# A change to a kernel

A Trainium2 kernel in Tile. Each change is traced through the code before it is run; then its result is given, and at the end why.

## The inputs

From the reference program:

~~~python
D_MODEL = 1024
BATCH = 1
SEQ = 256
DEPTH = 2
CTX_LEN = 256
GRID_W = 64
ATT_HEADS = 8
ATT_KV_HEADS = 2
ATT_GROUP = ATT_HEADS // ATT_KV_HEADS
ATT_HEAD_DIM = 64
WINDOW = 128
ATT_BLOCK = 128
BAND_SIDE = WINDOW // ATT_BLOCK
ROPE_BASE = 10000.0
ML_HEADS = 4
ML_DK = 64
ML_DV = 128
ML_CONV_W = 3
HG_HEADS = 4
HG_DK = 64
HG_DV = 128
CHUNK = 64
D_FF = ((8 * D_MODEL // 3 + 127) // 128) * 128
N_BRANCH = 3
N_SUB = 3
N_MOD = 3 * N_SUB
EPS = 1e-6
ATT_Q = ATT_HEADS * ATT_HEAD_DIM
ATT_KV = ATT_KV_HEADS * ATT_HEAD_DIM
ML_QK = ML_HEADS * ML_DK
ML_V = ML_HEADS * ML_DV
HG_K = HG_HEADS * HG_DK
HG_V = HG_HEADS * HG_DV
COLUMN_SIZES = (ATT_Q, ATT_KV, ATT_KV,
                ML_QK, ML_QK, ML_V, ML_V, 2 * ML_HEADS, 2 * ML_HEADS,
                HG_K, HG_K, HG_K, HG_V, HG_V,
                N_BRANCH * D_MODEL)
D_IN = sum(COLUMN_SIZES)
kernel_name = "hybrid_swa_mlstm_hgrn2_diffusion_block"
_drawn_inputs = setup_inputs
def setup_inputs(seed: int = 0) -> dict:
    key = jax.random.key(seed)
    ks = jax.random.split(key, 24)
    f32 = jnp.float32
    def nrm(k, shape, scale):
        return jax.random.normal(k, shape, f32) * scale
    return {
        "x": nrm(ks[0], (BATCH, SEQ, D_MODEL), 1.0),
        "c": nrm(ks[1], (BATCH, D_MODEL), 1.0),
        "ctx": nrm(ks[2], (BATCH, CTX_LEN, D_MODEL), 1.0),
        "c_ctx": nrm(ks[3], (D_MODEL,), 1.0),
        "w_ada": nrm(ks[4], (DEPTH, D_MODEL, N_MOD * D_MODEL), 0.5 * D_MODEL ** -0.5),
        "b_ada": nrm(ks[5], (DEPTH, N_MOD * D_MODEL), 0.02),
        "norm_pre": 1.0 + nrm(ks[6], (DEPTH, N_SUB, D_MODEL), 0.02),
        "norm_post": 1.0 + nrm(ks[7], (DEPTH, N_SUB, D_MODEL), 0.02),
        "ffn_w1": nrm(ks[8], (DEPTH, 2, D_MODEL, D_FF), D_MODEL ** -0.5),
        "ffn_w3": nrm(ks[9], (DEPTH, 2, D_MODEL, D_FF), D_MODEL ** -0.5),
        "ffn_w2": nrm(ks[10], (DEPTH, 2, D_FF, D_MODEL), D_FF ** -0.5),
        "w_in": nrm(ks[11], (DEPTH, D_MODEL, D_IN), D_MODEL ** -0.5),
        "att_sink": nrm(ks[12], (DEPTH, ATT_HEADS), 0.5),
        "ml_conv": nrm(ks[13], (DEPTH, ML_CONV_W, 2 * ML_QK), ML_CONV_W ** -0.5),
        "ml_f_bias": jnp.linspace(3.0, 6.0, ML_HEADS, dtype=f32) + nrm(ks[14], (DEPTH, 2, ML_HEADS), 0.1),
        "ml_norm": 1.0 + nrm(ks[15], (DEPTH, ML_V), 0.02),
        "hg_lb_logits": nrm(ks[16], (DEPTH, HG_K), 0.1),
        "hg_norm": 1.0 + nrm(ks[17], (DEPTH, HG_V), 0.02),
        "w_branch_att": nrm(ks[18], (DEPTH, ATT_Q, D_MODEL), ATT_Q ** -0.5),
        "w_branch_ml": nrm(ks[19], (DEPTH, ML_V, D_MODEL), ML_V ** -0.5),
        "w_branch_hg": nrm(ks[20], (DEPTH, HG_V, D_MODEL), HG_V ** -0.5),
        "w_out": nrm(ks[21], (DEPTH, D_MODEL, D_MODEL), D_MODEL ** -0.5),
    }
def setup_inputs(seed=0):
    import zlib
    import numpy as np
    out = dict(_drawn_inputs(seed))
    spreads = {}
    factors = {'norm_pre': 3.966,
     'norm_post': 5.436,
     'att_sink': 8.0,
     'ml_norm': 8.0,
     'hg_lb_logits': 8.0,
     'hg_norm': 8.0}
    for name, (base, spread) in spreads.items():
        noise = np.random.default_rng([zlib.crc32(name.encode()), seed]).standard_normal(out[name].shape)
        drawn = base * np.exp(spread * noise) if base else spread * noise
        out[name] = __import__('jax').numpy.asarray(drawn.astype(out[name].dtype))
    for name, factor in factors.items():
        out[name] = (out[name] * factor).astype(out[name].dtype)
    return out
~~~

## The kernel

This version passes the check below. Parts that the changes do not touch are left out, as marked.

~~~python
from contextlib import ExitStack, nullcontext
import numpy as np
import concourse.bacc as bacc
import concourse.bass as bass
import concourse.tile as tile
from concourse import mybir
from concourse.bass_utils import run_bass_kernel_spmd
F32 = mybir.dt.float32
F32R = mybir.dt.float32r
I32 = mybir.dt.int32
U8 = mybir.dt.uint8
AF = mybir.ActivationFunctionType
ALU = mybir.AluOpType
AX = mybir.AxisListType
PSUM = bass.MemoryType.PSUM
D = 1024
KD = 8
LX = 256
LC = 256
T = LC + LX
DFF = 2816
KF = DFF // 128
DEPTH = 2
EPS = 1e-6
GRID_W = 64
ROPE_BASE = 10000.0
OFF_AQ, OFF_AK, OFF_MQ, OFF_MV, OFF_MO = 0, 512, 768, 1280, 1792
OFF_GATE, OFF_HQ, OFF_HF, OFF_HI, OFF_HG, OFF_BR = 2304, 2320, 2576, 3088, 3600, 4112
C_ID, C_SEL, C_M = 0, 128, 130
NCONST = 386
R_MLN, R_HGN, R_CONV = 0, 8, 16
XS = (256, 512, 0)
CS = (0, 256, 1)
NSLAB = 30
NCAR = 17
NRAW, NHI = 3, 4
ACC, BX, MX = 3, 2, 3
FIN = ((16, 8), (16, 0), (16, 0), (0, 0))
MIXB = ((0, 8), (0, 0))
PU = 2
def consts():
    cf = np.zeros((128, NCONST), np.float32)
    i = np.arange(128)
    cf[:, C_ID:C_ID + 128] = np.eye(128)
    cf[:, C_M:C_M + 128] = np.where(i[None, :] <= i[:, None], 0.0, -1e30)
    cf[:, C_M + 128:C_M + 256] = np.where(i[None, :] >= i[:, None], 0.0, -1e30)
    for s in range(2):
        cf[:, C_SEL + s] = (i % 32 == s)
    rows = LX // GRID_W
    row = np.repeat(np.arange(rows, dtype=np.float32), GRID_W)
    col = np.tile(np.arange(GRID_W, dtype=np.float32), rows)
    inv = (np.float32(ROPE_BASE) ** (-np.arange(16, dtype=np.float32) / np.float32(16))).astype(np.float32)
    dp = i % 64
    pos = np.where((dp < 32)[:, None], row[None, :], col[None, :]).astype(np.float32)
    ang = (pos * inv[dp % 16][:, None]).astype(np.float32)
    sgn = np.where(dp % 32 < 16, -1.0, 1.0)[:, None]
    cos = np.cos(ang.astype(np.float64)).astype(np.float32)
    sin = (np.sin(ang.astype(np.float64)) * sgn).astype(np.float32)
    rope = np.stack([cos * np.float32(0.125), sin * np.float32(0.125), cos, sin], axis=1).astype(np.float32)
    lv = np.zeros((128, 7, 128), np.float32)
    for n in range(7):
        h = 1 << n
        lv[:, n, :] = (i[:, None] // (2 * h) == i[None, :] // (2 * h)) & (i[:, None] // h != i[None, :] // h)
    return cf, lv, rope
def body(tc, I, out, dbg=None):
    nc = tc.nc
    with tc.tile_pool(name="cst", bufs=1) as cst, \
            tc.tile_pool(name="slab", bufs=NSLAB) as slabp, \
            tc.tile_pool(name="tmp", bufs=4) as tmpp, \
            tc.tile_pool(name="sm", bufs=8) as smp, \
            tc.tile_pool(name="stg", bufs=3) as stg, \
            tc.tile_pool(name="acc", bufs=ACC, space=PSUM) as accp, \
            tc.tile_pool(name="bx", bufs=BX, space=PSUM) as bxp, \
            tc.tile_pool(name="mx", bufs=MX, space=PSUM) as mxp:
        cnt = [0]
        def nm(p):
            cnt[0] += 1
            return f"{p}{cnt[0]}"
        def slab(dt=F32, shape=(128, 2, 512)):
            return slabp.tile(list(shape), dt, name=nm("s"), tag="s")
        def tmp(shape=(128, 512)):
            return tmpp.tile(list(shape), F32, name=nm("t"), tag="t")
        def tmb(shape=(128, 512)):
            return tmpp.tile(list(shape), F32, name=nm("u"), tag="u")
        def small(shape, dt=F32):
            return smp.tile(list(shape), dt, name=nm("m"), tag="m")
        def acc(shape=(128, 512)):
            return accp.tile(list(shape), F32, name=nm("a"), tag="a")
        def bx(shape=(128, 512)):
            return bxp.tile(list(shape), F32, name=nm("b"), tag="b")
        def mx(shape=(128, 512)):
            return mxp.tile(list(shape), F32, name=nm("x"), tag="x")
        def four():
            n = min(ACC, 4)
            return [acc() for _ in range(n)] + [bx() for _ in range(4 - n)]
        def mark(label):
            if dbg is not None:
                dbg.append((label, nc.cur_bb.bb.instructions[-1].name))
        def cap(t, p0, np_, base, dims):
            v = t[p0:p0 + np_]
            return bass.AP(v.tensor, v.offset + base, [list(v.ap[0])] + [list(d) for d in dims])
        mm = nc.tensor.matmul
        V = nc.vector
        S = nc.scalar
        G = nc.gpsimd
        cf = cst.tile([128, C_M], F32, name="cf")
        nc.sync.dma_start(cf, I["cf"][:, 0:C_M])
        idr = cst.tile([128, 128], F32R, name="idr")
        idr2 = cst.tile([128, 64], F32R, name="idr2")
        mkr = cst.tile([128, 2, 128], F32R, name="mkr")
        lvm = cst.tile([128, 7, 128], U8, name="lvm")
        ident = cf[:, C_ID:C_ID + 128]
        ones = cst.tile([128, 1], F32, name="ones")
        V.memset(ones, 1.0)
        one1 = ones[:, 0:1]
        XT = cst.tile([128, KD, T], F32, name="XT")
        mods = [cst.tile([128, 72, 2], F32, name=f"mod{l}") for l in range(DEPTH)]
        nsink = cst.tile([128, DEPTH, 8], F32, name="nsink")
        fbias = cst.tile([128, DEPTH], F32, name="fbias")
        sc = cst.tile([128, KD, 32], F32, name="sc")
        lbc = cst.tile([128, 2, 2], F32, name="lbc")
        par = {}
        def rows(parts, dma):
            t = tmp((128, 128))
            for r0, n, src in parts:
                dma(t[r0:r0 + n], src)
            return t
        def rows_to_cols(parts, n, name, dma):
            return cols(rows(parts, dma), n, name)
        def cols(t, n, name):
            ps = mx((128, n))
            nc.tensor.transpose(ps, t[:n, :], ident[:n, :n])
            c = cst.tile([128, n], F32, name=name)
            V.tensor_copy(c, ps)
            return c
# ... lines 136 to 175 left out
        def load_tokens():
            tiles = []
            for src in (I["ctx"][0, 0:128], I["ctx"][0, 128:256], I["x"][0, 0:128], I["x"][0, 128:256]):
                t = slab(shape=(128, 1024))
                nc.sync.dma_start(t, src)
                tiles.append(t)
            return tiles
        def token_columns(b, t, ssq):
            S.activation(squares, t, AF.Square, accum_out=ssq[:, b:b + 1])
            for q in range(2):
                ps = (bx if q else acc)()
                for i in range(4):
                    nc.tensor.transpose(ps[:, 128 * i:128 * i + 128], t[:, 512 * q + 128 * i:512 * q + 128 * i + 128], ident)
                V.tensor_copy(XT[:, 4 * q:4 * q + 4, 128 * b:128 * b + 128], ps.rearrange("p (i t) -> p i t", i=4))
        def raw_load(src, nk, t=None):
            if t is None:
                t = stg.tile([128, 4, 256], F32, name=nm("raw"), tag="raw", bufs=NRAW)
            nc.sync.dma_start(t[:, :nk], src.rearrange("(k p) c -> p k c", p=128))
            return t
        def unit_load(src, nk):
            return [(raw_load(src[128 * b:128 * min(b + 4, nk)], min(4, nk - b)), min(4, nk - b)) for b in range(0, nk, 4)]
        def unit_split(raws, hold=False, eng=None):
            res = []
            for raw, n in raws:
                if hold:
                    hi, lo = slab(F32R, (128, 4, 256)), slab(F32R, (128, 4, 256))
                else:
                    hi = stg.tile([128, 4, 256], F32R, name=nm("wh"), tag="wh", bufs=NHI)
                    lo = stg.tile([128, 4, 256], F32R, name=nm("wl"), tag="wl", bufs=NHI)
                S.copy(hi[:, :n], raw[:, :n])
                (eng or V).tensor_tensor(lo[:, :n], raw[:, :n], hi[:, :n].bitcast(F32), op=ALU.subtract)
                res += [(hi[:, i], lo[:, i]) for i in range(n)]
            return res
        def unit(src, nk, hold=False, eng=None):
            res = []
            for b in range(0, nk, 4):
                n = min(4, nk - b)
                res += unit_split(unit_load(src[128 * b:128 * (b + n)], n), hold, eng)
            return res
        def mm3(ps, w, c0, h, a, b, first, last):
            n = len(w)
            for i in range(n):
                hi, lo = w[i]
# ... lines 219 to 222 left out
            return end.ins
        def mod_load(l, u, own):
            return [raw_load(I["w_ada"][l, 512 * i:512 * i + 512, 256 * u:256 * u + 256], 4,
                             slab(shape=(128, 4, 256)) if own else None) for i in range(2)]
        late = []
        def settle():
            while late:
                late.pop(0)()
        def mod_mm(l, u, raw, copy, defer=False):
            bank = mx()
            ps = bank[:, 0:256]
            for k in range(KD):
                j = 32 * (k % 4)
                mm(ps[j:j + 32, :], sc[:, k, :], raw[k // 4][:, k % 4, :], start=k < 4, stop=k >= 4, tile_position=(0, j))
            sb = tmp((128, 256))
            copy(sb, ps)
            def rest():
                p2 = bank[:, 256:260].rearrange("p (i s) -> p i s", i=2)
                for i in range(2):
                    mm(p2[:, i, :], sb[:, 128 * i:128 * i + 128], cf[:, C_SEL:C_SEL + 2], start=True, stop=True)
                V.tensor_tensor(mods[l][:, 2 * u:2 * u + 2, :], p2, par[f"b{l}"][:, 2 * u:2 * u + 2, None].to_broadcast([128, 2, 2]),
                                op=ALU.add)
            if defer:
                late.append(rest)
            else:
                rest()
        batch = []
        def mod_acc(l, u, raw):
            if len(batch) % 2 == 0:
                pair = slab()
            else:
                pair = batch[-1][2]
            batch.append((l, u, pair))
            for s in range(2):
                t = pair[:, (len(batch) - 1) % 2, 256 * s:256 * s + 256]
                for k in range(KD):
                    w, c = raw[k // 4][:, k % 4, :], sc[:, k, s:s + 1]
                    if k == 0:
                        V.tensor_scalar(t, w, c, None, op0=ALU.mult)
                    else:
                        V.scalar_tensor_tensor(t, w, c, t, op0=ALU.mult, op1=ALU.add)
            if len(batch) < 4:
                return
            items = batch[:]
            batch.clear()
            def sums():
                bank = mx()
                for j in range(4):
                    mm(bank[32 * j:32 * j + 32, :], one1.to_broadcast([128, 32]), items[j][2][:, j % 2, :], start=True, stop=True,
                       tile_position=(0, 32 * j))
                sb = tmp()
                S.copy(sb, bank)
                def rest():
                    p2 = mx((128, 2, 2, 128))
                    for s in range(2):
                        for i in range(2):
                            nc.tensor.transpose(p2[:, s, i, :], sb[:, 256 * s + 128 * i:256 * s + 128 * i + 128], ident)
                    for j, (l, u, _) in enumerate(items):
                        V.tensor_tensor(mods[l][:, 2 * u:2 * u + 2, :], p2[:, :, :, 32 * j].rearrange("p s i -> p i s"),
                                        par[f"b{l}"][:, 2 * u:2 * u + 2, None].to_broadcast([128, 2, 2]), op=ALU.add)
                late.append(rest)
            late.append(sums)
        def gvec(name, r0, n):
            return par[name][:, r0:r0 + n, None].to_broadcast([128, n, 2])
        def pre_cols(l, j, d0, n):
            settle()
            A = small((128, n, 2))
            V.scalar_tensor_tensor(A, mods[l][:, 24 * j + 8 + d0:24 * j + 8 + d0 + n, :], 1.0, gvec("pre", 8 * (3 * l + j) + d0, n),
                                   op0=ALU.add, op1=ALU.mult)
            return A
        def post_cols(l, j, w):
            settle()
            g = small((128, 8, 2))
            V.scalar_tensor_tensor(g, mods[l][:, 24 * j + 16:24 * j + 24, :], w, gvec("post", 8 * (3 * l + j), 8),
                                   op0=ALU.mult, op1=ALU.mult)
            return g
# ... lines 299 to 314 left out
        def row_bcast(y, j0, nb, ps):
            for b in range(nb):
                mm(ps[:, 128 * b:128 * b + 128], y[:, j0 + b:j0 + b + 1].to_broadcast([128, 128]), ident, start=True, stop=True)
        def col_sums(ps, j0, sq, nb, first, last):
            for b in range(nb):
                mm(ps[:, j0 + b:j0 + b + 1], sq[:, 128 * b:128 * b + 128], one1, start=first and b == 0, stop=last and b == nb - 1)
        class Pre:
            def __init__(self, l, j):
                self.l, self.j = l, j
                self.h = [None] * KD
                self.A = None
            def scaled(self, d, A, st, r):
                lo, hi, s = st
                u = tmp((128, 256))
                V.scalar_tensor_tensor(u, XT[:, d, lo:hi], A[:, s:s + 1], r, op0=ALU.mult, op1=ALU.mult)
                return d, st, u
            def split(self, d, st, u):
                lo, hi, s = st
                if self.h[d] is None:
                    self.h[d] = slab(F32R)
                h, B = self.h[d], mods[self.l][:, 24 * self.j + d, s:s + 1]
                ia = S.activation(h[:, 0, lo:hi], u, AF.Identity, bias=B, scale=1.0)
                iv = V.scalar_tensor_tensor(h[:, 1, lo:hi], u, B, h[:, 0, lo:hi].bitcast(F32), op0=ALU.add, op1=ALU.subtract)
                self.end = ia.ins, iv.ins
            def chunk(self, d, A, st, r):
                self.split(*self.scaled(d, A, st, r))
            def run(self, st, r):
                if self.A is None:
                    self.A = pre_cols(self.l, self.j, 0, KD)
                for d in range(KD):
                    self.chunk(d, self.A[:, d, :], st, r)
        def square_sum(dst, a, b, eng):
            S.activation(dst[:, a:b], XT[:, 0, a:b], AF.Square)
            for d in range(1, KD):
                q = tmp()
                S.activation(q[:, a:b], XT[:, d, a:b], AF.Square)
                eng.tensor_tensor(dst[:, a:b], dst[:, a:b], q[:, a:b], op=ALU.add)
        post_done, post_x = [], []
        class Post:
            def __init__(self, l, j, w, streams, follow=True):
                self.next = follow
                self.mk = (l, j, w)
                self.streams = streams
                self.cs, self.sb = {}, {}
            def begin(self, y, st):
                self.y = y
                self.aY, self.aG, self.aX, self.SX = st
                a, b = self.streams[0][0], self.streams[-1][1]
                if self.next:
                    square_sum(self.SX, a, b, G)
                R = smp.tile([128, KD, 2, 3], F32, name=nm("R"), tag="R", bufs=2)
                g = post_cols(*self.mk)
                V.memset(R[:, :, :, 0:1], 1.0)
                V.tensor_copy(R[:, :, :, 2], g)
                V.tensor_tensor(R[:, :, :, 1], g, g, op=ALU.mult)
                self.R = R
            def chunk(self, d, ps, sts):
                R = self.R
                y = self.y(d)
                a, b = sts[0][0], sts[-1][1]
                def scaled():
                    for lo, hi, s in sts:
                        S.activation(y[:, lo:hi], ps[:, lo:hi], AF.Copy, scale=R[:, d, s, 2:3])
                if d < 6:
                    scaled()
                    qy = self.aY if d == 0 else tmb()
                    S.activation(qy[:, a:b], ps[:, a:b], AF.Square)
                    acc2 = [(self.aY, qy, V)]
                    if self.next:
                        qg, qx = (self.aG, self.aX) if d == 0 else (tmp(), tmb())
                        for lo, hi, s in sts:
                            S.activation(qg[:, lo:hi], ps[:, lo:hi], AF.Square, scale=R[:, d, s, 2:3])
                        V.tensor_tensor(qx[:, a:b], XT[:, d, a:b], y[:, a:b], op=ALU.mult)
                        acc2 += [(self.aG, qg, G), (self.aX, qx, G)]
                    if d:
                        for acc_, q, e in acc2:
                            e.tensor_tensor(acc_[:, a:b], acc_[:, a:b], q[:, a:b], op=ALU.add)
                    return
                for lo, hi, s in sts:
                    qy = tmp((128, 256))
                    ia = S.activation(qy, ps[:, lo:hi], AF.Square)
                    if self.next:
                        qx = tmb((128, 256))
                        iv = V.tensor_tensor(qx, ps[:, lo:hi], XT[:, d, lo:hi], op=ALU.mult)
                        if d == 7:
                            post_done[:] = ia.ins, iv.ins
                    nq = 2 if self.next else 1
                    cs = self.cs[s]
                    for t in range(2):
                        tk = slice(128 * t, 128 * t + 128)
                        end = d == 7 and t == 1
                        mm(cs[:, t, 0:nq], qy[:, tk], R[:, d, s, 0:nq], start=False, stop=end and not self.next)
                        if self.next:
                            mm(cs[:, t, 2:3], qx[:, tk], R[:, d, s, 2:3], start=False, stop=end)
                scaled()
            def presum(self, sts):
                for lo, hi, s in sts:
                    cs = self.cs[s] = mx((128, 2, 4))
                    if not self.next:
                        for t in range(2):
                            mm(cs[:, t, 0:1], self.aY[:, lo + 128 * t:lo + 128 * t + 128], one1, start=t == 0, stop=False)
                        continue
                    rows = mx((128, 256))
                    for j, q in enumerate((self.aY, self.aG, self.aX, self.SX)):
                        mm(rows[32 * j:32 * j + 32, :], one1.to_broadcast([128, 32]), q[:, lo:hi], start=True, stop=True,
                           tile_position=(0, 32 * j))
                    sb = tmp((128, 256))
                    S.copy(sb, rows)
                    self.sb[s] = sb
            def presum2(self, sts):
                for _, _, s in sts:
                    for t in range(2 if self.next else 0):
                        mm(self.cs[s][:, t, :], self.sb[s][:, 128 * t:128 * t + 128], cap(cf, 0, 128, C_ID, [[32, 4]]), start=t == 0,
                           stop=False)
            def steps(self, st, pre):
                lo, hi, s = st
                y1 = rsqrt_cols(self.cs[s][:, :, 0], 2, 1.0 / D)
                t, m = small((128, 2, 4)), small((128, 2))
                V.tensor_scalar(t, self.cs[s], 1.0 / D, None, op0=ALU.mult)
                V.tensor_scalar(t[:, :, 2], t[:, :, 2], 2.0, None, op0=ALU.mult)
                V.tensor_scalar(t[:, :, 3], t[:, :, 3], EPS, None, op0=ALU.add)
                for i, q in ((2, t[:, :, 1]), (3, m)):
                    for k in range(2):
                        V.tensor_scalar(m[:, k:k + 1], q[:, k:k + 1], y1[:, k:k + 1], t[:, k, i:i + 1], op0=ALU.mult, op1=ALU.add)
                V.tensor_scalar(m, m, EPS, None, op0=ALU.max)
                after = yield
                r = mx((128, 256))
                with tc.issue_after(after) if after is not None else nullcontext():
                    row_bcast(y1, 0, 2, r)
                y2 = rsqrt_cols(None, 2, None, m)
                after = yield
                r2 = mx((128, 256))
                with tc.issue_after(after) if after is not None else nullcontext():
                    row_bcast(y2, 0, 2, r2)
                post_x.clear()
                if pre.A is None:
                    pre.A = pre_cols(pre.l, pre.j, 0, KD)
                for d in range(KD):
                    yt = self.y(d)[:, lo:hi]
                    xt = XT[:, d, lo:hi]
                    with tc.issue_after(tail[0]) if self.mk[0] == DEPTH - 1 and st is self.streams[-1] else nullcontext():
                        V.tensor_tensor(yt, yt, r, op=ALU.mult)
                    post_x.append(G.tensor_tensor(xt, xt, yt, op=ALU.add).ins)
                    pre.chunk(d, pre.A[:, d, :], st, r2)
                yield
            def finish(self, st):
                return rsqrt_cols(self.cs[st[2]][:, :, 0], 2, 1.0 / D)
        class Pending:
            def __init__(self, gen):
                self.gen = gen
                next(gen)
                self.left = 2
            def step(self, after=None):
                if self.left:
                    self.left -= 1
                    self.gen.send(after)
        fillers = []
        ahead = []
        def preload(n):
            for _ in range(n):
                if fillers:
                    m = fillers.pop(0)
                    ahead.append((*m, mod_load(*m, True)))
        def flush(n):
            settle()
            for _ in range(n):
                if ahead:
                    mod_mm(*ahead.pop(0), S.copy)
        pend = []
        def drain(after=None):
            for p_ in pend:
                while p_.left:
                    p_.step(after)
            pend.clear()
        def passes(accs, h, sts, hook=None):
            n = len(ahead)
            for s_, (lo, hi, _) in enumerate(sts):
                flush(-(-n // len(sts)))
                for i in range(KD):
                    for j, (ps, w, c0) in enumerate(accs):
                        if hook:
                            hook(i, j)
                        end = mm3(ps[:, lo:hi], w[i:i + 1], c0, h[i:i + 1], lo, hi, i == 0, i == KD - 1)
                    if s_ == 0 and pend and i in (1, 5):
                        pend[0].step(end)
                drain(end)
        def ffn(l, f, h, post, streams, pre, first=(None, None)):
            a, b = streams[0][0], streams[-1][1]
            W1, W3, W2 = I["ffn_w1"][l, f], I["ffn_w3"][l, f], I["ffn_w2"][l, f]
            g = []
            units, hook = first
            nxt = []
            def gate(p1, p3):
                t = tmb()
                S.activation(t[:, a:b], p1[:, a:b], AF.Silu)
                V.tensor_tensor(t[:, a:b], t[:, a:b], p3[:, a:b], op=ALU.mult)
                gt = slab(F32R)
                S.copy(gt[:, 0, a:b], t[:, a:b])
                V.tensor_tensor(gt[:, 1, a:b], t[:, a:b], gt[:, 0, a:b].bitcast(F32), op=ALU.subtract)
                g.append(gt)
            for gi in range(KF // 2):
                cols = slice(256 * gi, 256 * gi + 256)
                if gi == 0:
                    if units:
                        u1, u3 = units
                    else:
                        u1, u3 = [], []
                        for b0 in range(2):
                            with ExitStack() as es:
                                if len(streams) == 1:
                                    for e in (*post_done, *([post_x[2]] if b0 else [])):
                                        es.enter_context(tc.issue_after(e))
                                for u, w, e in ((u1, W1, G if b0 == 0 else V), (u3, W3, G if b0 == 0 else V)):
                                    u += unit(w[512 * b0:512 * b0 + 512, cols], 4, eng=e if len(streams) == 1 else V)
                    ps = four()
                    passes([(ps[0], u1, 0), (ps[1], u1, 128), (ps[2], u3, 0), (ps[3], u3, 128)], h,
                           [(a, b, 0)] if hook else streams, hook)
                else:
                    with ExitStack() as es:
                        if hook and gi == 1:
                            for e in pre0.end:
                                es.enter_context(tc.issue_after(e))
                        u1 = nxt.pop(0) if nxt else unit(W1[:, cols], KD)
                    ps = [acc(), acc()]
                    for c in range(2):
                        mm3(ps[c][:, a:b], u1, 128 * c, h, a, b, True, True)
                    u3 = nxt.pop(0) if nxt else unit(W3[:, cols], KD)
                    ps += [acc(), acc()]
                    for c in range(2):
                        mm3(ps[2 + c][:, a:b], u3, 128 * c, h, a, b, True, True)
                if hook and gi == 1:
                    setup_params()
                for c in range(2):
                    gate(ps[c], ps[2 + c])
                if gi + 1 < KF // 2 and not (hook and gi == 0):
                    for W in (W1, W3):
                        nxt.append(unit(W[:, 256 * gi + 256:256 * gi + 512], KD))
                if gi + 1 == KF // 2:
                    nxt.append(unit(W2[0:1024, 0:256], 8))
                for _ in range(len(late)):
                    late.pop(0)()
                while ahead:
                    mod_acc(*ahead.pop(0))
                if gi < 9:
                    preload(min(PU, FIN[2 * l + f][0] - PU * gi))
            st = [slab(), slab()]
            ys = {}
            def ysl(d):
                if d // 2 not in ys:
                    ys[d // 2] = slab()
                return ys[d // 2][:, d % 2]
            for dg in range(4):
                cols = slice(256 * dg, 256 * dg + 256)
                if dg == 0:
                    post.begin(ysl, [st[i // 2][:, i % 2] for i in range(4)])
                if dg == 3 and pre is None:
                    xout = [slab(shape=(128, 1024)) for _ in range(2)]
                    for t in range(2):
                        for q in range(2):
                            o = (bx if q else mx)()
                            for i in range(4):
                                nc.tensor.transpose(o[:, 128 * i:128 * i + 128], XT[:, 4 * q + i, 256 + 128 * t:384 + 128 * t], ident)
                            S.copy(xout[t][:, 512 * q:512 * q + 512], o)
                if dg < 3 or len(streams) == 1:
                    ps = [acc(), acc()]
                    for k0 in range(0, KF, 8):
                        nk = min(8, KF - k0)
                        u2 = nxt.pop(0) if nxt else unit(W2[128 * k0:128 * (k0 + nk), cols], nk)
                        for c in range(2):
                            mm3(ps[c][:, a:b], u2, 128 * c, g[k0:k0 + nk], a, b, k0 == 0, k0 + nk == KF)
                            if dg == 3 and k0 == 16 and c == 0:
                                post.presum2(streams)
                        if dg == 3 and k0 == 8:
                            post.presum(streams)
                    for c in range(2):
                        post.chunk(2 * dg + c, ps[c], streams)
                    if dg == 3:
                        assert pre is None
                        y1 = post.finish(streams[0])
                        for t in range(2):
                            for q in range(2):
                                o = (bx if q else mx)()
                                for i in range(4):
                                    nc.tensor.transpose(o[:, 128 * i:128 * i + 128], ysl(4 * q + i)[:, 256 + 128 * t:384 + 128 * t], ident)
                                ot = xout[t][:, 512 * q:512 * q + 512]
                                V.scalar_tensor_tensor(ot, o, y1[:, t:t + 1], ot, op0=ALU.mult, op1=ALU.add)
                            nc.sync.dma_start(out[0, 128 * t:128 * t + 128], xout[t])
                else:
                    pss = [[acc(), acc()], [acc(), bx()]]
                    ws = [unit(W2[128 * k0:128 * min(k0 + 8, KF), cols], min(8, KF - k0)) for k0 in range(0, KF, 8)]
                    def part(si, n):
                        lo, hi, _ = streams[si]
                        ends = []
                        for c in range(2):
                            ends.append(mm3(pss[si][c][:, lo:hi], ws[n], 128 * c, g[8 * n:8 * n + len(ws[n])], lo, hi, n == 0, n == 2))
                            if n == 2 and c == 0:
                                post.presum2([streams[si]])
                        if n == 1:
                            post.presum([streams[si]])
                        return ends
                    part(0, 0)
                    part(1, 0)
                    part(0, 1)
                    part(0, 2)
                    for c in range(2):
                        post.chunk(6 + c, pss[0][c], [streams[0]])
                    p_ = Pending(post.steps(streams[0], pre))
                    ends = part(1, 1)
                    p_.step(ends[0])
                    ends = part(1, 2)
                    p_.step(ends[0])
                    for c in range(2):
                        post.chunk(6 + c, pss[1][c], [streams[1]])
                    pend.append(Pending(post.steps(streams[1], pre)))
            preload(FIN[2 * l + f][1])
        def proj(Win, col0, n, h, a, b, cb):
            for u in range(n):
                w = unit(Win[:, col0 + 256 * u:col0 + 256 * u + 256], KD)
                for c in range(2):
                    ps = acc()
                    mm3(ps[:, a:b], w, 128 * c, h, a, b, True, True)
                    cb(2 * u + c, ps)
        def proj_tok(Win, col0, h, dst):
            for u in range(2):
                w = unit(Win[:, col0 + 256 * u:col0 + 256 * u + 256], KD)
                for t in range(4):
                    ps = acc((128, 256))
                    tk = slice(128 * t, 128 * t + 128)
                    for k in range(KD):
                        hi, lo = w[k]
                        mm(ps, h[k][:, 0, tk], hi, start=k == 0, stop=False)
                        mm(ps, h[k][:, 0, tk], lo, start=False, stop=False)
                        mm(ps, h[k][:, 1, tk], hi, start=False, stop=k == KD - 1)
                    S.copy(dst[t // 2][:, t % 2, 256 * u:256 * u + 256], ps)
        def split_to(dst, src):
            S.copy(dst[0], src)
            V.tensor_tensor(dst[1], src, dst[0].bitcast(F32), op=ALU.subtract)
        def readout(O, hds, gcol, res, a, b):
            n = (b - a) // 128
            cs = mx((128, 4 * len(hds)))
            for i, hd in enumerate(hds):
                t = tmp()
                S.activation(t[:, a:b], O[i][:, a:b], AF.Square)
                col_sums(cs, n * i, t[:, a:b], n, i == 0, i == len(hds) - 1)
                S.activation(res[hd][:, a:b], O[i][:, a:b], AF.Copy, scale=par["mix"][:, gcol + hd:gcol + hd + 1])
            y = rsqrt_cols(cs[:, :n * len(hds)], n * len(hds), 1.0 / 128)
            for i, hd in enumerate(hds):
                r = mx()
                row_bcast(y, n * i, n, r[:, a:b])
                V.tensor_tensor(res[hd][:, a:b], res[hd][:, a:b], r[:, a:b], op=ALU.mult)
        class Carriers:
            def __init__(self, n):
                self.t = [slab() for _ in range(n)]
                self.f4 = list(range(n))
                self.f2 = []
            def lowest(self):
                self.low = min(getattr(self, 'low', 99), len(self.f4))
            def a4(self):
                i = self.f4.pop(0)
                self.lowest()
                return (self.t[i], i, None)
            def a2(self):
                if not self.f2:
                    i = self.f4.pop(0)
                    self.f2 += [(i, 0), (i, 1)]
                i, k = self.f2.pop(0)
                return (self.t[i][:, k], i, k)
# ... lines 682 to 690 left out
        def r32(t):
            return t.bitcast(F32R)
        def mix(l, h, post, need_c, pre):
# ... lines 694 to 698 left out
            C = Carriers(NCAR)
# ... lines 700 to 716 left out
            def cb_hq(i, ps):
                t, q = tmb(), hqs[i][0]
                S.activation(t[:, a:b], ps[:, a:b], AF.Sigmoid)
                V.scalar_tensor_tensor(q[:, a:b], ps[:, a:b], 0.125, t[:, a:b], op0=ALU.mult, op1=ALU.mult)
                for d in range(2):
                    V.tensor_tensor(QP[i][:, d, a:b], q[:, a:b], Fb[i][:, d, a:b], op=ALU.mult)
# ... lines 723 to 726 left out
            def hgrn(ci):
# ... lines 728 to 730 left out
                A, ACX = [Ah[0][0], Ah[1][0]], Ah[2][0]
# ... lines 732 to 749 left out
                for n in range(9):
# ... lines 751 to 775 left out
                    if n < 8:
# ... lines 777 to 786 left out
                        t2 = smp.tile([128, 2, nb // 2], F32, name=nm("tot"), tag=f"tot{n}", bufs=2 if n > 2 else 1) if n else tmp((128, 2, 256))
# ... lines 788 to 790 left out
                O = []
# ... lines 792 to 806 left out
            MQ, MK = MQh[0], MKh[0]
            for ci in range(2):
                mark(f"hgrn{l}")
                O = hgrn(ci)
# ... lines 811 to 833 left out
            MV = [t[0] for t in MVh]
# ... lines 835 to 861 left out
            def scans(dst, src, op1):
                V.tensor_tensor_scan(dst[0:32], o32, src[0:32], 0.0, ALU.mult, op1)
                V.tensor_tensor_scan(dst[32:64, 255::-1], o32b, src[32:64, 255::-1], 0.0, ALU.mult, op1)
                V.tensor_tensor_scan(dst[32:64, 511:255:-1], o32b, src[32:64, 511:255:-1], dst[32:64, 0:1], ALU.mult, op1)
# ... lines 866 to 877 left out
            mcol = smp.tile([128, 2, 4, 2, 4], F32, name=nm("mcol"), tag="mcol", bufs=1)
# ... lines 879 to 884 left out
            RNG = {2: ((0, 384), (0, 512)), 3: ((0, 512), (128, 512)), 0: ((0, 128), (0, 256)), 1: ((0, 256), (128, 256))}
            DIAG = {2: 0, 3: 384, 0: 0, 1: 128}
            POS = (2, 0, 1, 3)
            BKS = (2, 3) + ((0, 1) if need_c else ())
# ... lines 889 to 968 left out
            for hd in range(4):
                mark(f"mlstm{l}")
                O = mlstm(hd)
                readout([O], [hd], R_MLN + 4 * l, res_ml, a, b)
            C.free(MQh, MKh, *MVh)
            Y = [t[0] for t in Yh]
# ... lines 975 to 977 left out
                def put(i, v):
                    rs[i] = slab(F32R)
                    split_to((rs[i][:, 0, a:b], rs[i][:, 1, a:b]), v)
# ... lines 981 to 984 left out
                    def cb_gate(i, ps):
                        t = tmb()
                        S.activation(t[:, a:b], ps[:, a:b], AF.Sigmoid)
                        if silu:
                            V.tensor_tensor(t[:, a:b], t[:, a:b], ps[:, a:b], op=ALU.mult)
                        V.tensor_tensor(t[:, a:b], t[:, a:b], res[i][:, a:b], op=ALU.mult)
                        put(i, t[:, a:b])
# ... lines 992 to 994 left out
                    def cb_br(i, ps):
                        S.activation(sg[i][:, a:b], ps[:, a:b], AF.Sigmoid)
# ... lines 997 to 1016 left out
            AQ, AKK = [t[0] for t in AQh], AKh[0]
            AV = AVh[0].rearrange("p (b c) -> p b c", b=4)
# ... lines 1019 to 1049 left out
            def attention(j):
# ... lines 1051 to 1057 left out
                P = {}
# ... lines 1059 to 1092 left out
                def turn(bk, e, dst):
                    n = 4 if bk >= 2 else 2
                    pt = mx((128, n, 128))
                    for s in range(n):
                        nc.tensor.transpose(pt[:, s, :], P[bk, e][:, 128 * s:128 * s + 128], ident)
                    S.copy(dst[:, :, 128 * (bk % 2):128 * (bk % 2) + 128], pt)
                ph = {bk: scores(bk) for bk in (2, 3)}
                if need_c:
# ... lines 1101 to 1107 left out
                if need_c:
# ... lines 1109 to 1113 left out
                    C.free(ph[0])
                o = mx()
                if need_c:
                    for s in range(2):
                        for e in range(2):
                            mm(o[p0s[e], 0:256], AV[:, s, gc], PTc[e][:, s, :], start=s == 0, stop=False, tile_position=(0, 64 * e))
                for s in range(4):
                    for e in range(2):
                        mm(o[p0s[e], 256:512], AV[:, s, gc], PTx[e][:, s, :], start=s == 0 and not need_c, stop=s == 3, tile_position=(0, 64 * e))
                C.free(*pth)
                if need_c:
                    C.free(pch)
                S.copy(res_at[j][:, a:b], o[:, a:b])
            mark(f"att{l}")
            for j in range(4):
                attention(j)
            C.free(*AQh, AKh, AVh)
            mark(f"GBml{l}")
            gate_branch(1, 1, OFF_MO, False, res_ml, resm, "w_branch_ml")
            mark(f"GBat{l}")
            gate_branch(2, 0, None, False, res_at, resa, "w_branch_att")
            mark(f"wout{l}")
            sth = [C.a4(), C.a4()]
            post.begin(lambda d: Y[d // 2][:, d % 2], [sth[i // 2][0][:, i % 2] for i in range(4)])
            ws = []
            preload(MIXB[l][0])
            for dg in range(4):
                ws.append(unit(I["w_out"][l][:, 256 * dg:256 * dg + 256], KD, dg > 0 and need_c))
                if dg == 0 or not need_c:
                    pw = [acc(), acc()]
                    for c in range(2):
                        mm3(pw[c][:, a:b], ws[dg], 128 * c, yh, a, b, True, True)
                        if dg == 3:
                            (post.presum2 if c else post.presum)(streams)
                    for c in range(2):
                        post.chunk(2 * dg + c, pw[c], streams)
            ends = []
            for st in streams:
                if need_c:
                    for dg in range(1, 4):
                        pw = [acc(), acc()]
                        for c in range(2):
                            end = mm3(pw[c][:, st[0]:st[1]], ws[dg], 128 * c, yh, st[0], st[1], True, True)
                            if pend and (dg, c) in ((1, 0), (2, 1)):
                                pend[0].step(end)
                        if dg == 3:
                            post.presum([st])
                            post.presum2([st])
                        for c in range(2):
                            post.chunk(2 * dg + c, pw[c], [st])
                drain()
                pend.append(Pending(post.steps(st, pre)))
            if not need_c:
                drain()
            preload(MIXB[l][1])
        mark("setup")
        order = tc.manual_schedule(engines={mybir.EngineType.PE, mybir.EngineType.SP, mybir.EngineType.DVE, mybir.EngineType.Activation})
        order.__enter__()
        rc = rows([(0, 8, I["c"].rearrange("b (k p) -> (b k) p", p=128)), (8, 8, I["c_ctx"].rearrange("(k p) -> k p", p=128))],
                  nc.sync.dma_start)
        rb = rows([(0, 72, I["b_ada"][0].rearrange("(k p) -> k p", p=128))], nc.scalar.dma_start)
        rp = rows([(0, 48, I["norm_pre"].rearrange("l s (k p) -> (l s k) p", p=128))], nc.scalar.dma_start)
        tiles = load_tokens()
        W1, W3 = I["ffn_w1"][0, 0][:, 0:256], I["ffn_w3"][0, 0][:, 0:256]
        raws, lds, u1, u3 = [], [], [], []
        def load0(u):
            if u < 4:
                raws.append((mod_load(0, u, True), mod_load(0, 4 + u, True)))
            if u < 2:
                lds.append((unit_load(W1[512 * u:512 * u + 512], 4), unit_load(W3[512 * u:512 * u + 512], 4)))
        load0(0)
        V.memset(sc, 0.0)
        c = cols(rc, 16, "cc")
        S.activation(sc[:, :, 0:2], c.rearrange("p (s k) -> p k s", s=2), AF.Silu)
        ssq = small((128, 4))
        squares = slab(shape=(128, 1024))
        for b in range(4):
            token_columns(b, tiles[b], ssq)
            if b == 0:
                par["b0"] = cols(rb, 72, "pb0")
                par["pre"] = cols(rp, 48, "ppre")
        both = [CS, XS]
        pre = pre0 = Pre(0, 0)
        y0 = rsqrt_cols(ssq, 4, 1.0 / D)
        mark("mod0")
        def mods0(u):
            mod_mm(0, u, raws[u][0], V.tensor_copy, True)
            mod_mm(0, 4 + u, raws[u][1], V.tensor_copy, True)
            settle()
        def split0(u, i):
            (u1, u3)[i].extend(unit_split(lds[u][i], eng=V if i else G))
        def chunks(d):
            A = pre_cols(0, 0, d, 2)
# ... lines 1207 to 1216 left out
        def hook(d, j):
            if d in (1, 3, 5) and j == 0:
                mods0((d + 1) // 2)
                chunks(d + 1)
            if (d, j) == (KD - 1, 3):
                order.__exit__(None, None, None)
        rr0 = mx()
        mod_mm(0, 0, raws[0][0], V.tensor_copy, True)
        row_bcast(y0, 0, 4, rr0)
        mod_mm(0, 4, raws[0][1], V.tensor_copy, True)
        settle()
        pre.h = [slab(F32R) for _ in range(KD)]
        chunks(0)
        for u in range(1, 4):
            load0(u)
        first = ((u1, u3), hook)
        fillers += [(0, u) for u in range(8, 36)]
        fillers += [(1, u) for u in range(36)]
        for l in range(DEPTH):
            last = l == DEPTH - 1
            sts = [XS] if last else both
            mark(f"F0_{l}")
            pm = Pre(l, 1)
            ffn(l, 0, pre.h, Post(l, 0, 0.5, both), both, pm, first)
            first = (None, None)
            mark(f"hgproj{l}")
            pf = Pre(l, 2)
            mix(l, pm.h, Post(l, 1, 1.0, sts), not last, pf)
            mark(f"F1_{l}")
            pre = Pre(l + 1, 0) if not last else None
            ffn(l, 1, pf.h, Post(l, 2, 0.5, sts, not last), sts, pre)
def kernel(**inputs):
    arrays = {k: np.asarray(v) for k, v in inputs.items()}
    arrays["cf"], arrays["lv"], arrays["rope"] = consts()
    nc = bacc.Bacc("TRN2", target_bir_lowering=False, num_devices=1)
    io = {k: nc.dram_tensor(f"in_{k}_dram", v.shape, mybir.dt.from_np(v.dtype), kind="ExternalInput").ap() for k, v in arrays.items()}
    out = nc.dram_tensor("out_0_dram", (1, LX, D), F32, kind="ExternalOutput").ap()
    with tile.TileContext(nc) as tc:
        body(tc, io, out)
    r = run_bass_kernel_spmd(nc, [{f"in_{k}_dram": v for k, v in arrays.items()}], core_ids=[0])
    return np.asarray(r.results[0]["out_0_dram"]).reshape(1, LX, D)
~~~

## The check

Each version is built for the chip and then run in the instruction-level simulator with its race detector on. The run must end, and the outputs must be finite and agree with the reference within bounds. A version can fail by a data race, a semaphore race, a deadlock, NaN or inf, wrong values, a read of memory that it has not written, or a refusal by the build. The simulator fills memory that was never written with NaN and refuses most reads of bytes that still belong to an earlier tile. Tile gives a tile its slot at its first write; tiles of one tag take their slots in the order in which the code first writes them, while other ready work may be reordered; a deadlock over slots is found when the kernel is built.

## Change 1, to the kernel above

~~~diff
--- before.py
+++ after.py
@@ -35,9 +35,7 @@
 NCAR = 17
 NRAW, NHI = 3, 4
 ACC, BX, MX = 3, 2, 3
-FIN = ((16, 8), (16, 0), (16, 0), (0, 0))
-MIXB = ((0, 8), (0, 0))
-PU = 2
+FIN = (((1, 1, 1, 2, 1, 1, 1, 1), (1, 1, 1)), ((1, 1, 1, 2, 1, 1, 1, 1), (1,)), ((1, 1, 1, 2, 1, 1, 1, 1), (1,)), ((), ()))
 def consts():
     cf = np.zeros((128, NCONST), np.float32)
     i = np.arange(128)
@@ -247,39 +245,40 @@
             else:
                 rest()
         batch = []
+        def wide_load(l, u, i):
+            t = slab()
+            nc.sync.dma_start(t, I["w_ada"][l, 256 * i:256 * i + 256, 512 * u:512 * u + 512].rearrange("(k p) c -> p k c", p=128))
+            return t
         def mod_acc(l, u, raw):
-            if len(batch) % 2 == 0:
-                pair = slab()
-            else:
-                pair = batch[-1][2]
-            batch.append((l, u, pair))
-            for s in range(2):
-                t = pair[:, (len(batch) - 1) % 2, 256 * s:256 * s + 256]
-                for k in range(KD):
-                    w, c = raw[k // 4][:, k % 4, :], sc[:, k, s:s + 1]
-                    if k == 0:
-                        V.tensor_scalar(t, w, c, None, op0=ALU.mult)
-                    else:
-                        V.scalar_tensor_tensor(t, w, c, t, op0=ALU.mult, op1=ALU.add)
-            if len(batch) < 4:
+            t = slab()
+            batch.append((l, u, t))
+            for i in range(4):
+                r = raw[i] if i < len(raw) else wide_load(l, u, i)
+                for k in (2 * i, 2 * i + 1):
+                    for s in range(2):
+                        w, c = r[:, k % 2, :], sc[:, k, s:s + 1]
+                        if k == 0:
+                            V.tensor_scalar(t[:, s], w, c, None, op0=ALU.mult)
+                        else:
+                            V.scalar_tensor_tensor(t[:, s], w, c, t[:, s], op0=ALU.mult, op1=ALU.add)
+            if len(batch) < 2:
                 return
             items = batch[:]
             batch.clear()
             def sums():
                 bank = mx()
                 for j in range(4):
-                    mm(bank[32 * j:32 * j + 32, :], one1.to_broadcast([128, 32]), items[j][2][:, j % 2, :], start=True, stop=True,
+                    mm(bank[32 * j:32 * j + 32, :], one1.to_broadcast([128, 32]), items[j // 2][2][:, j % 2, :], start=True, stop=True,
                        tile_position=(0, 32 * j))
                 sb = tmp()
                 S.copy(sb, bank)
                 def rest():
-                    p2 = mx((128, 2, 2, 128))
-                    for s in range(2):
-                        for i in range(2):
-                            nc.tensor.transpose(p2[:, s, i, :], sb[:, 256 * s + 128 * i:256 * s + 128 * i + 128], ident)
+                    p2 = mx((128, 4, 128))
+                    for i in range(4):
+                        nc.tensor.transpose(p2[:, i, :], sb[:, 128 * i:128 * i + 128], ident)
                     for j, (l, u, _) in enumerate(items):
-                        V.tensor_tensor(mods[l][:, 2 * u:2 * u + 2, :], p2[:, :, :, 32 * j].rearrange("p s i -> p i s"),
-                                        par[f"b{l}"][:, 2 * u:2 * u + 2, None].to_broadcast([128, 2, 2]), op=ALU.add)
+                        V.tensor_tensor(mods[l][:, 4 * u:4 * u + 4, :], cap(p2, 0, 128, 64 * j, [[128, 4], [32, 2]]),
+                                        par[f"b{l}"][:, 4 * u:4 * u + 4, None].to_broadcast([128, 4, 2]), op=ALU.add)
                 late.append(rest)
             late.append(sums)
         def gvec(name, r0, n):
@@ -470,16 +469,15 @@
                     self.gen.send(after)
         fillers = []
         ahead = []
-        def preload(n):
+        def preload(n, parts=4):
             for _ in range(n):
-                if fillers:
-                    m = fillers.pop(0)
-                    ahead.append((*m, mod_load(*m, True)))
-        def flush(n):
-            settle()
-            for _ in range(n):
-                if ahead:
-                    mod_mm(*ahead.pop(0), S.copy)
+                m = fillers.pop(0)
+                ahead.append((*m, [wide_load(*m, i) for i in range(parts)]))
+        def gather():
+            for _ in range(len(late)):
+                late.pop(0)()
+            while ahead:
+                mod_acc(*ahead.pop(0))
         pend = []
         def drain(after=None):
             for p_ in pend:
@@ -487,9 +485,8 @@
                     p_.step(after)
             pend.clear()
         def passes(accs, h, sts, hook=None):
-            n = len(ahead)
+            settle()
             for s_, (lo, hi, _) in enumerate(sts):
-                flush(-(-n // len(sts)))
                 for i in range(KD):
                     for j, (ps, w, c0) in enumerate(accs):
                         if hook:
@@ -504,6 +501,7 @@
             g = []
             units, hook = first
             nxt = []
+            now, then = FIN[2 * l + f]
             def gate(p1, p3):
                 t = tmb()
                 S.activation(t[:, a:b], p1[:, a:b], AF.Silu)
@@ -551,12 +549,11 @@
                         nxt.append(unit(W[:, 256 * gi + 256:256 * gi + 512], KD))
                 if gi + 1 == KF // 2:
                     nxt.append(unit(W2[0:1024, 0:256], 8))
-                for _ in range(len(late)):
-                    late.pop(0)()
-                while ahead:
-                    mod_acc(*ahead.pop(0))
-                if gi < 9:
-                    preload(min(PU, FIN[2 * l + f][0] - PU * gi))
+                gather()
+                if gi < len(now):
+                    preload(now[gi])
+            assert not ahead
+            preload(sum(then[:1]), 2)
             st = [slab(), slab()]
             ys = {}
             def ysl(d):
@@ -588,6 +585,8 @@
                             post.presum(streams)
                     for c in range(2):
                         post.chunk(2 * dg + c, ps[c], streams)
+                    gather()
+                    preload(sum(then[dg + 1:dg + 2]), 2)
                     if dg == 3:
                         assert pre is None
                         y1 = post.finish(streams[0])
@@ -615,7 +614,9 @@
                     part(0, 0)
                     part(1, 0)
                     part(0, 1)
+                    gather()
                     part(0, 2)
+                    settle()
                     for c in range(2):
                         post.chunk(6 + c, pss[0][c], [streams[0]])
                     p_ = Pending(post.steps(streams[0], pre))
@@ -626,7 +627,6 @@
                     for c in range(2):
                         post.chunk(6 + c, pss[1][c], [streams[1]])
                     pend.append(Pending(post.steps(streams[1], pre)))
-            preload(FIN[2 * l + f][1])
         def proj(Win, col0, n, h, a, b, cb):
             for u in range(n):
                 w = unit(Win[:, col0 + 256 * u:col0 + 256 * u + 256], KD)
@@ -1136,7 +1136,6 @@
             sth = [C.a4(), C.a4()]
             post.begin(lambda d: Y[d // 2][:, d % 2], [sth[i // 2][0][:, i % 2] for i in range(4)])
             ws = []
-            preload(MIXB[l][0])
             for dg in range(4):
                 ws.append(unit(I["w_out"][l][:, 256 * dg:256 * dg + 256], KD, dg > 0 and need_c))
                 if dg == 0 or not need_c:
@@ -1165,7 +1164,6 @@
                 pend.append(Pending(post.steps(st, pre)))
             if not need_c:
                 drain()
-            preload(MIXB[l][1])
         mark("setup")
         order = tc.manual_schedule(engines={mybir.EngineType.PE, mybir.EngineType.SP, mybir.EngineType.DVE, mybir.EngineType.Activation})
         order.__enter__()
@@ -1230,8 +1228,8 @@
         for u in range(1, 4):
             load0(u)
         first = ((u1, u3), hook)
-        fillers += [(0, u) for u in range(8, 36)]
-        fillers += [(1, u) for u in range(36)]
+        fillers += [(0, u) for u in range(4, 18)]
+        fillers += [(1, u) for u in range(18)]
         for l in range(DEPTH):
             last = l == DEPTH - 1
             sts = [XS] if last else both
~~~

### Trace

1. The hunks in order.
 - Constants: `FIN` becomes tuples; `MIXB` and `PU` go.
 - `mod_acc`: raws become four slabs of 256 rows x 512 columns, one slab `t` holds both streams, a batch is two units; `sums`/`rest` index `mx` banks and `mods` differently.
 - `preload(n, parts)`, new `gather`, `flush` removed; `passes` calls `settle()`.
 - `ffn`: `now, then`, preloads per `gi`, half preloads per `dg`, and `gather()`/`settle()` inside the two-stream `dg == 3`.
 - `mix`: two preloads removed. Fillers: `range(4, 18)` and `range(18)`.

2. Does the filler count match the pops, now that `if fillers` is gone? Fillers: 14 + 18 = 32. Pops: 9+3, 9+1, 9+1, 0 = 32. `fillers.pop(0)` never meets an empty list. Setup covers 256-column units 0 to 7, which is 2048 columns = wide units 0 to 3, so starting at 4 leaves no gap. The last, u = 17, ends at column 9216 and at `mods` column 72.

3. Are all batches completed? ffn(0,0) takes units 4 to 12 in the `gi` loop and 13, 14, 15 later: six pairs. ffn(0,1) takes (0,16), (0,17), (1,0) to (1,6), then (1,7): five pairs. ffn(1,0) takes (1,8) to (1,17): five pairs. No odd unit is left over.

4. Is each `mods` column written before use? In ffn(0,0): gi0 loads 4, gi1 5, gi2 6, gi3 7 and 8, gi4 9, gi5 10, gi6 11, gi7 12. `gather` runs the entries of `late` that were present, then `mod_acc`. Units 4,5: batch full at gi2, `sums` gi3, `rest` gi4. `post_cols(0,0)` reads columns 16..23 = units 4,5 at dg0. `Pre(0,1)` reads columns 24..39 = units 6 to 9: batch full at gi5, `sums` gi6, `rest` gi7. Units 10,11: `sums` gi8, `rest` gi9; the mixer's post needs them. `Pre(0,2)` reads 48..63 = units 12 to 15. Unit 13 is accumulated at dg0, 14 at dg1, 15 at dg2; `sums` of 14,15 runs in the `gather()` after `part(0, 1)`, and `rest` in the `settle()` after `part(0, 2)`. The mixer comes after. Gates (0,16),(0,17) finish at gi4 of ffn(0,1); (1,0) to (1,3) finish later in ffn(0,1), before `Pre(1,0)`. Layer 1 follows the same way: `Post(1,0)` needs (1,4),(1,5), `Pre(1,1)` needs (1,6) to (1,9), and (1,8),(1,9) are the first two of ffn(1,0). This closes.

5. Is `assert not ahead` met? The last loop preload is at gi7 and gi8 gathers it; gi9 and gi10 add none. For ffn(1,1) nothing is ever loaded.

6. Arithmetic of the new reduction. `wide_load(l,u,i)` holds rows 256i..256i+255 as k%2; `for k in (2 * i, 2 * i + 1)` uses `r[:, k % 2, :]` with `sc[:, k, s:s+1]`: matching rows. k = 0 writes `t[:, s]` for both s before any accumulation. Bank rows 32j hold item j//2, stream j%2. After the transposes, `p2[:, i, 32j]` is column 128i+p. `cap(p2, 0, 128, 64 * j, [[128, 4], [32, 2]])` for item 1, i = 3, s = 1 is 64+384+32 = 480 = 3*128+96, row 32*3. That is correct and within 512 elements. Output and bias are [128,4,2].

7. Legality. `p2` is the only PSUM input of the VectorE add; the bias is in SBUF. The four ones matmuls write 32-partition column tiles of one bank with start set, in different quadrants; the Trainium skill's PSUM page makes the zero region bank x quadrants, so none clears another. Partitions come from dim 0 in `cap`. One fp32 bank holds each 512-column output.

8. Slab slots, 30 of them, in the `gi` loop of ffn(0,0). h = 8, g = 2(gi+1).
 - gi4 gate: 8+10+8 raws+1 = 27; `mod_acc(7)` 28; after its raws are free, unit 8 fits.
 - gi5: 8+12+4+3 = 27. gi6: 8+14+4+2 = 28.
 - gi7: 8+16+4+1 = 29, `t` of unit 11 makes 30; its four raws go; unit 12 loads: 8+16+2+4 = 30.
 - gi8: the first gate slab is the 31st. Can it be released? `sums` of 10,11 writes only `mx` and `tmp` and frees two slabs, so it can go ahead. Then 8+18+4 = 30, and `t` of unit 12 is the 31st.

9. What frees a slot for that `t`? h is last read by the matmuls of gi10. These need accumulators, which `gate` frees by Silu and multiply into `tmb` before it writes any slab. Gates of gi9 and gi10 need four `u` tiles, and there are four. Weight splits use `wh`/`wl`. So the gi9 and gi10 matmuls are ready work, h is released, and `t` is written. The old code gives a check: at its gi8, 8+18+4 raws+1 pair = 31, with the next pair behind it, released only by this same route. No cycle here.

10. Slabs in the `dg` loop of ffn(0,0). dg0: 22 g + t12 + 2 raws + 2 `st` + 1 `ys` = 28; t13 29; third raw 30; the fourth takes the slot of raw 0, already read. dg1: 22+2 t+2 raws+2+2 = 30; `sums` frees two; t14 gives 29, third raw 30, fourth replaces one. dg2: 22+t14+2 raws+2+3 = 30, then t15 is the 31st.

11. Is t15 stuck? Its raws wait for it, and t14 waits for `sums`. But `part(0, 0)` and `part(1, 0)` are the last readers of g[0:8] and need no slab: accumulators come from dg2's chunks, `ws[0]` uses `wh`/`wl`, and the third weight unit's four-slot wait also ends with `part(1, 0)`. Eight slabs come free with no need for t15. The next slab writers, the third and fourth raws of unit 15, then `ys[3]` and the next h, follow in order.

12. Other tags there. `mx` order is rows0, bank, cs0, p2: rows0 is freed by its copy, cs0 alone persists, so three banks suffice. `t` holds `self.sb[1]` and the sums' `sb`, two of four, both read by `presum2` and `rest` without a new `tmp`. Later steps again have cs1, rows1 and r, as before.

13. Removed `flush`: does any caller need it? The printed callers are only `passes`. The old eight units left after ffn(0,0) must have been consumed inside `mix`, part of which is left out; a call of `passes` there would explain it, but no verdict rests on the unseen line. With no `ahead` outside `ffn`, nothing is left to flush, and slot pressure in the mixer falls.

14. Forecast: values and timing of `mods` hold. The riskiest new access is the first write of `t` for unit 15 with all 30 slabs taken; the reads of g[0:8] in `part(0, 0)` and `part(1, 0)`, which need no slab, release it. A pass is expected, with residual risk in slot scheduling.

Verdict before the run: it passes the check (chance of passing: 82 in 100).

### Result

The version passed the check. It also gave the right result on a Trainium2 chip.

## Why change 1 passed

A near version read memory that it had not written, or went out of bounds:

~~~text
RuntimeError: Attempt to read data for sbuf tensor mod1_89 (id: 14) accessed memory that's uninitialized
~~~

From that version to this one:

~~~diff
--- before.py
+++ after.py
@@ -36,5 +36,5 @@
 NRAW, NHI = 3, 4
 ACC, BX, MX = 3, 2, 3
-FIN = (((1, 1, 1, 2, 1, 1, 1, 1), (1, 1, 1)), ((1, 1, 1, 2, 1, 1, 1, 1), (1,)), ((1,) * 8, ()), ((), ()))
+FIN = (((1, 1, 1, 2, 1, 1, 1, 1), (1, 1, 1)), ((1, 1, 1, 2, 1, 1, 1, 1), (1,)), ((1, 1, 1, 2, 1, 1, 1, 1), (1,)), ((), ()))
 def consts():
     cf = np.zeros((128, NCONST), np.float32)
~~~

The version holds because every wide unit is reduced into `mods` before `pre_cols` or `post_cols` reads it. The deciding rule is in the code: the counts in `FIN` must exhaust `fillers`.

`fillers` has 14 + 18 = 32 units. The tuples pop 12, 10, 10 and 0, which is also 32. Each count is even, so `if len(batch) < 2: return` strands no unit, and the `gather()` and `settle()` calls run `sums` and `rest`.

The near version used `((1,) * 8, ())` for `ffn(1, 0)`. It popped 12 + 10 + 8 = 30, so (1,16) and (1,17) stayed in `fillers`. `mods[1]` columns 64 to 71 were then never written. The first reader is likely `post_cols(1, 2, 0.5)`, which takes `24 * j + 16` to `24 * j + 24`, that is 64 to 72. The message names only tensor `mod1_89` and no instruction. No printed check catches the shortfall, since `assert not ahead` looks at loaded units and not at the rest of `fillers`. The third entry `((1, 1, 1, 2, 1, 1, 1, 1), (1,))` adds the two missing units.

The other risk was the 30 slabs. The slab for unit 15 comes when all are held, and the last reads of `g[0:8]` in `part(0, 0)` and `part(1, 0)` release eight. The build found no deadlock.

The trace in hindsight. The forecast was right. Steps 2 and 3 decided it: 32 pops for 32 units, in six, five and five pairs. Step 4 then followed the columns to their readers. These steps exclude exactly the near version's fault, though step 4 gave layer 1 briefly and did not name `post_cols(1, 2, 0.5)`.



Steps 8 to 11 rested partly on the scheduler moving ready matmuls past a blocked slab write; the clean build settles that no slot cycle exists. Step 13 guessed at a left-out call of `passes` in `mix`; the pass shows that removing `flush` broke nothing, while the call itself stays unseen.

To carry over. When precomputation is spread over a table of load counts, sum the table against the work list and map the last units to the columns their final reader takes. An assertion on loaded work says nothing about work never loaded.
